# A change to a kernel

A Trainium2 kernel in Tile. Each change is traced through the code before it is run; then its result is given, and at the end why.

## The reference

~~~python
import jax, jax.numpy as jnp
from jax import lax
import numpy as np
D_MODEL = 1024
BATCH = 1
SEQ = 1024
DEPTH = 1
CTX_LEN = 256
GRID_W = 64
D_MIX = 1024
HEAD_DIM = 64
N_Q_HEADS = 8
N_KV_HEADS = 2
Q_PER_KV = N_Q_HEADS // N_KV_HEADS
D_ATTN = N_Q_HEADS * HEAD_DIM
D_KV = N_KV_HEADS * HEAD_DIM
N_GM_GROUPS = 8
GM_GROUP_DIM = 64
D_GM = N_GM_GROUPS * GM_GROUP_DIM
CHUNK = 128
Q_BLOCK = 128
D_IN = D_ATTN + 2 * D_KV + 2 * D_GM
ROPE_THETA = 10000.0
N_EXPERTS = 16
CAPACITY_FACTOR = 2
EXPERT_FF = 2048
EPS = 1e-6
kernel_name = "hybrid_gqa_gmlp_ecmoe_dit_layer"
def rmsnorm(x, g):
    xf = x.astype(jnp.float32)
    y = xf * lax.rsqrt(jnp.mean(xf * xf, axis=-1, keepdims=True) + EPS)
    return (y * g.astype(jnp.float32)).astype(x.dtype)
def adaln(cvec, w_mod, b_mod):
    m = jax.nn.silu(cvec) @ w_mod + b_mod
    return jnp.split(m, 6, axis=-1)
def axial_rope(row, col):
    n_freq = HEAD_DIM // 4
    inv = ROPE_THETA ** (-jnp.arange(n_freq, dtype=jnp.float32) / n_freq)
    ang = jnp.concatenate([row[:, None].astype(jnp.float32) * inv,
                           col[:, None].astype(jnp.float32) * inv], axis=-1)
    return jnp.cos(ang), jnp.sin(ang)
def apply_rope(x, cos, sin):
    shape = (cos.shape[0],) + (1,) * (x.ndim - 3) + (cos.shape[-1],)
    cos = cos.reshape(shape).astype(x.dtype)
    sin = sin.reshape(shape).astype(x.dtype)
    x1, x2 = jnp.split(x, 2, axis=-1)
    return jnp.concatenate([x1 * cos - x2 * sin, x1 * sin + x2 * cos], axis=-1)
def modulate(x, g, shift, scale):
    return rmsnorm(x, g) * (1 + scale) + shift
def split_in_proj(w_in):
    return jnp.split(w_in, [D_ATTN, D_ATTN + 2 * D_KV], axis=1)
def queries(h, w_q, q_gain):
    b, n = h.shape[:2]
    return rmsnorm((h @ w_q).reshape(b, n, N_KV_HEADS, Q_PER_KV, HEAD_DIM), q_gain)
def keys_values(h, w_kv, k_gain):
    b, n = h.shape[:2]
    k, v = jnp.split(h @ w_kv, 2, axis=-1)
    k = rmsnorm(k.reshape(b, n, N_KV_HEADS, HEAD_DIM), k_gain)
    return k, v.reshape(b, n, N_KV_HEADS, HEAD_DIM)
def gqa_attend(q, k, v):
    b, nq = q.shape[:2]
    scale = HEAD_DIM ** -0.5
    def block(qb):
        s = jnp.einsum('bqkgd,bskd->bkgqs', qb, k).astype(jnp.float32) * scale
        p = jax.nn.softmax(s, axis=-1).astype(v.dtype)
        return jnp.einsum('bkgqs,bskd->bqkgd', p, v)
    nb = nq // Q_BLOCK
    qb = jnp.moveaxis(q.reshape(b, nb, Q_BLOCK, N_KV_HEADS, Q_PER_KV, HEAD_DIM), 1, 0)
    o = lax.map(block, qb)
    return jnp.moveaxis(o, 0, 1).reshape(b, nq, D_ATTN)
def spatial_gating(h, w_gm, v_gain, w_s, b_s):
    b, n = h.shape[:2]
    u, vv = jnp.split(jax.nn.gelu(h @ w_gm, approximate=False), 2, axis=-1)
    vv = rmsnorm(vv, v_gain).reshape(b, n // CHUNK, CHUNK, N_GM_GROUPS, GM_GROUP_DIM)
    mixed = jnp.einsum('gij,bcjgd->bcigd', w_s, vv) + b_s.T[:, :, None]
    return u * mixed.reshape(b, n, D_GM)
def expert_choice_ffn(h, w_router, w1, w3, w2):
    n, d = h.shape[1], h.shape[2]
    cap = CAPACITY_FACTOR * n // N_EXPERTS
    aff = jax.nn.softmax((h @ w_router).astype(jnp.float32), axis=-1)
    gate, idx = lax.top_k(jnp.swapaxes(aff, 1, 2), cap)
    xe = jax.vmap(lambda hb, ib: hb[ib])(h, idx)
    hid = jax.nn.silu(jnp.einsum('becd,edf->becf', xe, w1)) * jnp.einsum('becd,edf->becf', xe, w3)
    ye = jnp.einsum('becf,efd->becd', hid, w2) * gate[..., None].astype(h.dtype)
    def scatter(yb, ib):
        return jnp.zeros((n, d), h.dtype).at[ib.reshape(-1)].add(yb.reshape(-1, d))
    return jax.vmap(scatter)(ye, idx)
def hybrid_layer(xl, xc, c, c_ctx, cos, sin, w_mod, b_mod, g_mix, g_ffn, w_in, q_gain, k_gain,
                 v_gain, w_s, b_s, w_out, w_router, w1, w3, w2, update_ctx):
    sh1, sc1, gt1, sh2, sc2, gt2 = [m[:, None, :] for m in adaln(c, w_mod, b_mod)]
    csh1, csc1, cgt1, csh2, csc2, cgt2 = adaln(c_ctx, w_mod, b_mod)
    w_q, w_kv, w_gm = split_in_proj(w_in)
    hl = modulate(xl, g_mix, sh1, sc1)
    hc = modulate(xc, g_mix, csh1, csc1)
    kc, vc = keys_values(hc, w_kv, k_gain)
    ql = apply_rope(queries(hl, w_q, q_gain), cos, sin)
    kl, vl = keys_values(hl, w_kv, k_gain)
    kl = apply_rope(kl, cos, sin)
    k_all = jnp.concatenate([kl, kc], axis=1)
    v_all = jnp.concatenate([vl, vc], axis=1)
    mix_l = jnp.concatenate([gqa_attend(ql, k_all, v_all),
                             spatial_gating(hl, w_gm, v_gain, w_s, b_s)], axis=-1)
    xl_new = xl + gt1 * (mix_l @ w_out)
    xl_new = xl_new + gt2 * expert_choice_ffn(modulate(xl_new, g_ffn, sh2, sc2), w_router, w1, w3, w2)
    if update_ctx:
        qc = queries(hc, w_q, q_gain)
        mix_c = jnp.concatenate([gqa_attend(qc, kc, vc),
                                 spatial_gating(hc, w_gm, v_gain, w_s, b_s)], axis=-1)
        xc = xc + cgt1 * (mix_c @ w_out)
        xc = xc + cgt2 * expert_choice_ffn(modulate(xc, g_ffn, csh2, csc2), w_router, w1, w3, w2)
    return xl_new, xc
def setup_inputs(seed: int = 0) -> dict:
    key = jax.random.key(seed)
    ks = jax.random.split(key, 21)
    f32 = jnp.float32
    L = DEPTH
    def nrm(k, shape, s):
        return jax.random.normal(k, shape, f32) * s
    return {
        "x": nrm(ks[0], (BATCH, SEQ, D_MODEL), 1.0),
        "c": nrm(ks[1], (BATCH, D_MODEL), 1.0),
        "ctx": nrm(ks[2], (BATCH, CTX_LEN, D_MODEL), 1.0),
        "c_ctx": nrm(ks[3], (D_MODEL,), 1.0),
        "w_mod": nrm(ks[4], (L, D_MODEL, 6 * D_MODEL), D_MODEL ** -0.5),
        "b_mod": nrm(ks[5], (L, 6 * D_MODEL), 0.02),
        "g_mix": 1.0 + nrm(ks[6], (L, D_MODEL), 0.02),
        "g_ffn": 1.0 + nrm(ks[7], (L, D_MODEL), 0.02),
        "w_in": nrm(ks[8], (L, D_MODEL, D_IN), D_MODEL ** -0.5),
        "q_gain": 1.0 + nrm(ks[9], (L, HEAD_DIM), 0.02),
        "k_gain": 1.0 + nrm(ks[10], (L, HEAD_DIM), 0.02),
        "v_gain": 1.0 + nrm(ks[11], (L, D_GM), 0.02),
        "w_s": nrm(ks[12], (L, N_GM_GROUPS, CHUNK, CHUNK), CHUNK ** -0.5),
        "b_s": 1.0 + nrm(ks[13], (L, N_GM_GROUPS, CHUNK), 0.02),
        "w_out": nrm(ks[14], (L, D_MIX, D_MODEL), D_MIX ** -0.5),
        "w_router": nrm(ks[15], (L, D_MODEL, N_EXPERTS), D_MODEL ** -0.5),
        "w1": nrm(ks[16], (L, N_EXPERTS, D_MODEL, EXPERT_FF), D_MODEL ** -0.5),
        "w3": nrm(ks[17], (L, N_EXPERTS, D_MODEL, EXPERT_FF), D_MODEL ** -0.5),
        "w2": nrm(ks[18], (L, N_EXPERTS, EXPERT_FF, D_MODEL), EXPERT_FF ** -0.5),
        "g_final": 1.0 + nrm(ks[19], (D_MODEL,), 0.02),
    }
def reference(x, c, ctx, c_ctx, w_mod, b_mod, g_mix, g_ffn, w_in, q_gain, k_gain, v_gain,
              w_s, b_s, w_out, w_router, w1, w3, w2, g_final):
    n_lat = x.shape[1]
    rows = n_lat // GRID_W
    row = jnp.repeat(jnp.arange(rows), GRID_W)
    col = jnp.tile(jnp.arange(GRID_W), rows)
    cos, sin = axial_rope(row, col)
    xl, xc = x, ctx
    for layer in range(DEPTH):
        xl, xc = hybrid_layer(xl, xc, c, c_ctx, cos, sin, w_mod[layer], b_mod[layer], g_mix[layer],
                              g_ffn[layer], w_in[layer], q_gain[layer], k_gain[layer], v_gain[layer],
                              w_s[layer], b_s[layer], w_out[layer], w_router[layer], w1[layer],
                              w3[layer], w2[layer], update_ctx=layer + 1 < DEPTH)
    return rmsnorm(xl, g_final)
_drawn_inputs = setup_inputs
def setup_inputs(seed=0):
    import zlib
    import numpy as np
    out = dict(_drawn_inputs(seed))
    spreads = {}
    factors = {'ctx': 4.481,
     'g_mix': 2.947,
     'g_ffn': 2.778,
     'q_gain': 8.0,
     'k_gain': 8.0,
     'v_gain': 4.111,
     'b_s': 3.405,
     'g_final': 2.832}
    for name, (base, spread) in spreads.items():
        noise = np.random.default_rng([zlib.crc32(name.encode()), seed]).standard_normal(out[name].shape)
        drawn = base * np.exp(spread * noise) if base else spread * noise
        out[name] = __import__('jax').numpy.asarray(drawn.astype(out[name].dtype))
    for name, factor in factors.items():
        out[name] = (out[name] * factor).astype(out[name].dtype)
    return out
~~~

## The kernel

This version passes the check below. Parts that the changes do not touch are left out, as marked.

~~~python
from contextlib import ExitStack
from itertools import chain, cycle
import concourse.bass as bass
import concourse.tile as tile
from concourse import mybir
from concourse._compat import with_exitstack
F32 = mybir.dt.float32
F32R = mybir.dt.float32r
BF = mybir.dt.bfloat16
I32 = mybir.dt.int32
AF = mybir.ActivationFunctionType
OP = mybir.AluOpType
AX = mybir.AxisListType
PSUM = bass.MemoryType.PSUM
P = 128
D = 1024
S = 1024
CTX = 256
NT = S // P
NC = CTX // P
NK = NT + NC
DJ = D // P
HD = 64
NQ = 8
NKV = 2
QPK = NQ // NKV
NE = 16
CAP = 128
FF = 2048
EPS = 1e-6
BIG = 4096.0
def rows(ap, r0, nr, c0, nc_):
    w = ap.shape[-1]
    return bass.AP(tensor=ap.tensor, offset=ap.offset + r0 * w + c0,
                   ap=[[w, P], [P * w, nr // P], [1, nc_]])
def bcast(ap, n):
    return bass.AP(tensor=ap.tensor, offset=ap.offset, ap=[[0, P], [1, n]])
@with_exitstack
def layer(ctx: ExitStack, tc: tile.TileContext, a, out, dbg=None):
    nc = tc.nc
    dbg = dbg or {}
    def pool(name, bufs=1, side=None, **kw):
        return tc.alloc_tile_pool(name=name, bufs=bufs, side=side, reuse_waits="tile", **kw)
# ... lines 44 to 48 left out
    def w_pair():
        return [[whl.tile([P, 2, 512], F32R, name=n) for n in ("whi", "wlo")] for _ in range(2)]
    def w_part(pair, jj):
        return [w[:, jj % 2, :] for w in pair[jj // 2]]
    ident = consts.tile([P, P], F32, name="ident")
    nc.gpsimd.memset(ident, 1.0)
    nc.gpsimd.affine_select(out=ident, in_=ident, compare_op=OP.is_equal, fill=0.0, base=0,
                            pattern=[[-1, P]], channel_multiplier=1)
    sel4 = consts.tile([4, 2], F32, name="sel4")
    nc.vector.tensor_add(sel4, ident[:4, 0:2], ident[:4, 2:4])
    mhalf = consts.tile([P, 20], F32, name="mhalf")
    nc.vector.memset(mhalf, -0.5)
    junk = consts.tile([P, 1], F32, name="junk")
    onec = consts.tile([P, 1], F32, name="onec")
    nc.vector.memset(onec, 1.0)
    def rsqrt_mean(dst, ss, n, w):
        nc.vector.tensor_scalar(dst, ss, 1.0 / n, EPS, op0=OP.mult, op1=OP.add)
        nc.gpsimd.tensor_tensor(dst, dst, mhalf[:, :w], op=OP.pow)
    NV = 32 + 48 + 8
    colv = consts.tile([P, NV], F32, name="colv")
    csil = consts.tile([P, DJ, 2], F32, name="csil")
    c4 = consts.tile([P, DJ, 4], F32R, name="c4")
    modc = consts.tile([P, 16, 2], F32, name="modc")
    modl = consts.tile([P, 32], F32, name="modl")
    B1, B2 = modc[:, 0:8, :], modl[:, 8:16]
    G1 = consts.tile([P, DJ, 2], F32, name="G1")
    G2 = consts.tile([P, DJ], F32, name="G2")
    wr = consts.tile([P, DJ, NE], F32, name="wr")
    brow = consts.tile([P, NE], F32, name="brow")
    affs = consts.tile([P, NT, NE], F32, name="affs")
    gate = consts.tile([P, NE], F32, name="gate")
    idx = consts.tile([P, NE], I32, name="idx")
    mixp = pool("mixp")
    HA = [mixp.tile([P, 2, DJ, P], F32R, name=f"H{i}") for i in range(2)]
    gms = pool("gms")
    def gm_tile(dt):
        return gms.tile([P, 4096], dt, name="gm")
    kvp = pool("kvp")
    K1 = kvp.tile([P, NKV, NK * P], F32R, name="K1")
    V = kvp.tile([P, NK * NKV, HD], F32, name="V")
    cosG, sinG = (kvp.tile([P, NT, 2, 32], F32, name=n) for n in ("cosG", "sinG"))
    QD = [kvp.tile([P, NQ, 2, HD], F32, name="qd")]
    pa = pool("pa", 1)
    HL = [kvp.tile([P, 4, DJ, P], F32R, name="HL0")]
    def h1_tiles(dt):
        return [kvp.tile([P, 4, DJ, P], dt, name=n) for n in ("HL1", "HH1")]
    def h_part(w, t):
        return (HA[t // 2][:, t % 2] if t < 4 else HH1[:, t - 4]) if w == 0 else HL[t // 4][:, t % 4]
    psA = pool("psA", 1, space=PSUM)
    xs = pool("xs", 1, side="right")
    mS = tc.manual_schedule()
    mS.__enter__()
    vecs = xs.tile([NV, P], F32, name="vecs")
# ... lines 102 to 104 left out
    pv = psA.tile([P, 512], F32, name="tp", bufs=3)
# ... lines 106 to 108 left out
    nc.vector.tensor_sub(c4[:, :, 2:4], csil, c4[:, :, 0:2].bitcast(F32))
    def split_to(hi, lo, src, eng=None):
        nc.scalar.copy(hi, src)
        (eng or nc.vector).tensor_tensor(lo, src, hi.bitcast(F32), op=OP.subtract)
    XS = {}
    gm4 = gm_tile(F32)
    def x_load(kt):
        XS[kt] = gm4[:, (kt - 4) * D:(kt - 3) * D] if 4 <= kt < 8 else xs.tile(
            [P, D], F32, name="x", bufs=4)
        nc.sync.dma_start(XS[kt], a["x"][kt * P:(kt + 1) * P, :] if kt < NT else
                          a["ctx"][(kt - NT) * P:(kt - NT + 1) * P, :])
    def x_prep(kt):
        x = XS[kt]
        jk = xs.tile([P, D], BF, name="jk")
        r = xs.tile([P, 1], F32, name="r", bufs=3)
        nc.scalar.activation(jk, x, AF.Square, accum_out=r)
        rsqrt_mean(r, r, D, 1)
        yield
        nc.vector.tensor_scalar(x, x, r, None, op0=OP.mult)
        yield
    def x_steps(kts):
        gs = [x_prep(kt) for kt in kts]
        next(gs[0])
        for g, g2 in zip(gs, gs[1:] + [iter(())]):
            next(g2, None)
            yield
            next(g)
            yield
    def modulate(g, n, j):
        i = 1 if g == 2 else 0
        pt = psA.tile([P, 512], F32, name="tp", bufs=3)[:, :n * P]
        for t in range(n):
            nc.tensor.transpose(pt[:, t * P:(t + 1) * P], XS[g * 4 + t][:, j * P:(j + 1) * P], ident)
        h = xs.tile([P, 512], F32, name="h", bufs=2)[:, :n * P]
        pv, hv = (w.rearrange("p (t c) -> p t c", t=n) for w in (pt, h))
        parts = [(slice(0, 2), HA[0]), (slice(2, 4), HA[1])] if g == 0 else [(slice(0, n), HH1 if g == 1 else HHC)]
        for t, hi in parts:
            nc.scalar.activation(hi[:, :, j, :], pv[:, t], AF.Identity, scale=G1[:, j, i:i + 1], bias=B1[:, j, i:i + 1])
        nc.vector.tensor_scalar(h, pt, G1[:, j, i:i + 1], B1[:, j, i:i + 1], op0=OP.mult, op1=OP.add)
        for t, hi in parts:
            nc.vector.tensor_sub(HL[g][:, t, j, :], hv[:, t], hi[:, :, j, :].bitcast(F32))
    def kv_group(g, side, steps):
        n = 2 if g == 2 else 4
        ps = [psA.tile([P, 512], F32, name="pj", bufs=4) for _ in range(n)]
        modulate(g, n, 0)
        modulate(g, n, 1)
        if g == 0:
            split_to(*wkv2, rkv[:, 2:4, :])
        for j in range(DJ):
            if j + 2 < DJ:
                modulate(g, n, j + 2)
            for t in range(n):
                hh = (HHC[:, t] if g == 2 else h_part(0, g * 4 + t))[:, j, :]
                hl = HL[g][:, t, j, :]
                nc.tensor.matmul(ps[t][:, :256], hh, wkv[j // 4][0][:, j % 4, :], start=(j == 0), stop=False)
                nc.tensor.matmul(ps[t][:, :256], hh, wkv[j // 4][1][:, j % 4, :], start=False, stop=False)
                nc.tensor.matmul(ps[t][:, :256], hl, wkv[j // 4][0][:, j % 4, :], start=False, stop=(j == DJ - 1))
            for _ in range(steps):
                next(side, None)
        for t in range(n):
            kt = g * 4 + t
            nc.scalar.copy(kraw[:, kt], ps[t][:, :128].rearrange("p (g d) -> p g d", g=NKV))
            nc.scalar.copy(V[:, kt * NKV:(kt + 1) * NKV], ps[t][:, 128:256].rearrange("p (g d) -> p g d", g=NKV))
    pm1 = psA.tile([P, 512], F32, name="pk", bufs=1)[:, :32].rearrange("p (b i) -> p b i", i=2)
    wraw = [rawp.tile([P, 4, 512], F32, name="raw") for _ in range(2)]
# ... lines 174 to 176 left out
    wraw += [rawp.tile([P, 4, 512], F32, name="raw") for _ in range(2)]
    CB = (2, 3, 0, 1)
    def mod_load(n):
        nc.sync.dma_start(wraw[n], rows(a["w_mod"], n % 2 * 512, 512, CB[n // 2] * 512, 512))
    def mod_rows(n):
        jh = n % 2
        if jh == 0:
            XS["pr"] = psA.tile([P, 512], F32, name="pj", bufs=4)
# ... lines 185 to 189 left out
        for jj in range(4):
# ... lines 191 to 194 left out
            nc.tensor.matmul(pr[:4, :], c4[:, j, :], wh, start=(j == 0), stop=False)
            nc.tensor.matmul(pr[:4, :], c4[:, j, :], wl, start=False, stop=(j == DJ - 1))
    def mod_columns(n, pr):
        mr = xs.tile([P, 512], F32, name="h", bufs=2)[:4]
        nc.vector.tensor_copy(mr, pr[:4, :])
        for b in range(4):
            nc.tensor.matmul(pm1[:, CB[n] * 4 + b, :], mr[:, b * P:(b + 1) * P], sel4, start=True, stop=True)
# ... lines 202 to 210 left out
    for n in range(8):
        mod_rows(n)
        if n == 2:
            pv = psA.tile([P, 512], F32, name="tp", bufs=3)
            nc.tensor.transpose(pv[:, :NV], vecs, ident[:NV, :NV])
            nc.vector.tensor_copy(colv, pv[:, :NV])
            gmixc, gffnc, bmodc, bsc = colv[:, 16:24], colv[:, 24:32], colv[:, 32:80], colv[:, 80:88]
        if n % 2 == 0 and n:
            mod_columns(n // 2 - 1, pr)
        pr = XS["pr"]
# ... lines 221 to 227 left out
    wkv = w_pair()
    xst = x_steps(range(4))
    next(xst)
    mod_columns(3, pr)
    for _ in range(2):
        next(xst)
    nc.vector.tensor_tensor(modc, pm1, bmodc[:, :16].unsqueeze(2).to_broadcast([P, 16, 2]), op=OP.add)
    nc.vector.scalar_tensor_tensor(G1, modc[:, 8:16, :], 1.0, gmixc.unsqueeze(2).to_broadcast([P, DJ, 2]),
                                   op0=OP.add, op1=OP.mult)
    for _ in xst:
# ... lines 238 to 240 left out
    wraw = [rawp.tile([P, 4, 512], F32, name="raw") for _ in range(2)]
# ... lines 242 to 244 left out
    def w_steps():
        for jh in range(2):
            for jj in range(4):
                split_to(*w_part(wb[jh], jj), wraw[jh][:, jj, :], nc.gpsimd)
                yield
    wkv2 = wkv[1]
    wkv = [[w.rearrange("p a b -> p (a b)").rearrange("p (j c) -> p j c", j=4) for w in h] for h in wkv]
    cosT, sinT = (pa.tile([P, NT, 32], F32, name=n) for n in ("cosT", "sinT"))
    qgb = pa.tile([P, 2, 32], F32, name="qgb")
    kgb = pa.tile([P, HD], F32, name="kgb")
    vgb = pa.tile([P, 512], F32, name="vgb")
    wsT = pa.tile([P, 8, P], F32, name="wsT")
    kraw = pa.tile([P, NK, NKV, HD], F32, name="kraw")
    for kt in (8, 9):
        x_load(kt)
    hl1, HH1 = h1_tiles(F32R)
    HL.append(hl1)
    kv_group(0, x_steps(range(4, 8)), 1)
    ws = chain(x_steps((8, 9)), w_steps())
    kv_group(1, ws, 1)
    gmc = gm_tile(F32R).rearrange("p (i t j c) -> p i t j c", i=2, t=2, j=DJ)
    HHC = gmc[:, 0]
    HL.append(gmc[:, 1])
    kv_group(2, ws, 1)
# ... lines 269 to 274 left out
    wsr = pq_.tile([P, 8, P], F32, name="kr")
    nc.sync.dma_start(wsr, a["w_s"].rearrange("g i j -> i g j"))
    NS = 3 * NT
    C0 = (768 + 512, 768, 0)
    plan = {}
    def at(s, k, f, *args):
        plan.setdefault((s, k), []).append((f, args))
    wst = [wb, [None, None], [None, None]]
    wrest = rawp.tile([P, 4, 512], F32, name="raw")
    def w_load(n, jh, jj):
        r0 = jh * 512 + jj * P
        nc.sync.dma_start(wrest[:, jj, :], a["w_in"][r0:r0 + P, C0[n]:C0[n] + 512])
    def w_split(n, jh, jj):
        if jj == 0:
            wst[n][jh] = w_pair()
        split_to(*w_part(wst[n][jh], jj), wrest[:, jj, :], nc.vector if jh and jj % 2 == 0 else nc.gpsimd)
    for n in (1, 2):
        s0 = (n - 1) * NT
# ... lines 293 to 297 left out
    wg = rawp.tile([P, 4, 512], F32, name="raw")
    gs = {}
    def g_load(n):
        if n < 64:
            cb, j = divmod(n, DJ)
            nc.sync.dma_start(wg[:, n % 4, :], a["w_mod"][j * P:(j + 1) * P, 2048 + cb * 512:2560 + cb * 512])
    def g_unit(n):
        cb, j = divmod(n, DJ)
        if n < 64:
            if j == 0:
                gs[cb] = pq_.tile([P, 512], F32, name="g", bufs=2)
# ... lines 309 to 313 left out
        if j == 2 and cb:
            gs["pm"] = psA.tile([P, 512], F32, name="pk", bufs=1)
            for b_ in range(4):
                nc.tensor.matmul(gs["pm"][:, b_:b_ + 1], gs[cb - 1][:, b_ * P:(b_ + 1) * P], onec, start=True, stop=True)
        if j == 4 and cb:
            c = (cb - 1) * 4
            nc.vector.tensor_tensor(modl[:, c:c + 4], gs["pm"][:, :4], bmodc[:, 16 + c:20 + c], op=OP.add)
# ... lines 321 to 331 left out
    def k_norm(step):
        kv = kraw.rearrange("p t g d -> p (t g) d")
        if step == 0:
            ks["big"] = pq_.tile([P, NK, NKV, HD], F32, name="big")
            ks["ss"] = pq_.tile([P, NK * NKV], F32, name="kss")
# ... lines 337 to 345 left out
        if step == 4:
            ks["kr"] = pq_.tile([P, NT, NKV * 2, 32], F32, name="kr")
# ... lines 348 to 360 left out
    def k_pair(t2, step):
        if step == 0:
            kd = ks["kd"] = pq_.tile([P, 2, NKV, 2, HD], F32, name="vp")
# ... lines 364 to 367 left out
        if step == 1:
            pk = psA.tile([P, 512], F32, name="tp", bufs=3)
# ... lines 370 to 384 left out
    def ws_transposed():
        for h in range(2):
            pw = psA.tile([P, 512], F32, name="tp", bufs=3)
            for g in range(4):
                nc.tensor.transpose(pw[:, g * P:(g + 1) * P], wsr[:, h * 4 + g, :], ident)
            nc.scalar.copy(wsT[:, h * 4:h * 4 + 4, :], pw.rearrange("p (g i) -> p g i", g=4))
# ... lines 391 to 393 left out
    def v_norm(t):
        vg = vst[t] = pq_.tile([P, 512], F32, name="vv", bufs=2)
        nc.scalar.activation(vg, ps[t], AF.Gelu)
        sq = pq_.tile([P, 512], BF, name="jk")
        r = vst["r", t] = pq_.tile([P, 1], F32, name="r", bufs=2)
        nc.scalar.activation(sq, vg, AF.Square, accum_out=r)
        rsqrt_mean(r, r, 512, 1)
    def v_gain(t):
        if t % 2 == 0:
            vst["vp"] = pq_.tile([P, 8, 2, 64], F32, name="vp")
        nc.vector.scalar_tensor_tensor(vst["vp"][:, :, t % 2, :], vst[t].rearrange("p (g d) -> p g d", g=8),
                                       vst["r", t], vgb.rearrange("p (g d) -> p g d", g=8), op0=OP.mult, op1=OP.mult)
    def v_mix(t, hf):
        pm = vst["pm", hf] = psA.tile([P, 512], F32, name="tp", bufs=3).rearrange("p (g s d) -> p g s d", g=4, s=2)
        for gg in range(4):
            nc.tensor.matmul(pm[:, gg], wsT[:, hf * 4 + gg, :], vst["vp"][:, hf * 4 + gg], start=True, stop=True)
    def v_bias(t, hf):
        for s_ in range(2):
            nc.vector.tensor_tensor(
                gmall[t + s_].rearrange("p (g d) -> p g d", g=8)[:, hf * 4:hf * 4 + 4, :], vst["pm", hf][:, :, s_, :],
                bsc[:, hf * 4:hf * 4 + 4].unsqueeze(2).to_broadcast([P, 4, 64]), op=OP.add)
    for t in range(NT):
        at(t + 1, 0, v_norm, t)
        at(t + 1, 4, v_gain, t)
        if t % 2:
            for hf in range(2):
                at(t + 2, hf, v_mix, t - 1, hf)
                at(t + 2, 2 + hf, v_bias, t - 1, hf)
    gmt = gm_tile(F32)
    gmall = [gmt[:, t * 512:(t + 1) * 512] for t in range(NT)]
    def u_gate(s):
        u = pq_.tile([P, 512], F32, name="vv", bufs=2)
        nc.scalar.activation(u, ps[s], AF.Gelu)
        nc.gpsimd.tensor_tensor(gmall[s - NT], gmall[s - NT], u, op=OP.mult)
    for s in range(NT, 2 * NT):
        at(s + 1, 4 if s == NT else 0, u_gate, s)
    qall = []
    def q_tables():
        g = qgb[:, None].to_broadcast([P, NT, 2, 32])
        nc.gpsimd.tensor_tensor(cosG, cosT.unsqueeze(2).to_broadcast([P, NT, 2, 32]), g, op=OP.mult)
        nc.gpsimd.tensor_tensor(sinG, sinT.unsqueeze(2).to_broadcast([P, NT, 2, 32]), g, op=OP.mult)
    at(14, 7, q_tables)
    qst = {}
    def q_norm(t):
        if t == 0:
            qst["tmp"] = pq_.tile([P, NK, NKV, HD], F32, name="big").rearrange("p t g d -> p (t g d)")
        sq = qst["tmp"][:, :512]
        nc.scalar.activation(sq, ps[2 * NT + t], AF.Square)
        ss = qst["ss", t] = kvp.tile([P, NQ], F32, name="ss", bufs=2)
        nc.vector.tensor_reduce(out=ss, in_=sq.rearrange("p (h d) -> p h d", h=NQ), axis=AX.X, op=OP.add)
        rsqrt_mean(ss, ss, HD, NQ)
    def q_gain(t):
        if t < NT - 1:
            qn = pq_.tile([P, NQ, HD], F32, name="vv", bufs=2)
        else:
            qn = pb_.tile([P, 512], F32, name="pf", bufs=4).rearrange("p (h d) -> p h d", h=NQ)
# ... lines 450 to 458 left out
    def q_rotate(t):
        qn = qst[t]
        xv = qn.rearrange("p h (s i) -> p h s i", s=2)
        if t % 4 == 0:
            w = mixp.tile([P, 2048], F32, name=f"H{t // 4}")
            qall.extend(w[:, i * 512:(i + 1) * 512] for i in range(4))
        dv = qall[t].rearrange("p (h s i) -> p h s i", h=NQ, s=2)
        ts = qst["tmp"][:, 512:1024] if t < NT - 1 else pb_.tile([P, 512], F32, name="pf", bufs=4)
# ... lines 467 to 479 left out
    def small_loads():
        nc.sync.dma_start(qgb.rearrange("p s i -> p (s i)"), bcast(a["q_gain"], HD))
        nc.sync.dma_start(wr, a["w_router"].rearrange("(j p) e -> p j e", p=P))
    at(10, 0, small_loads)
    hflat = [w.rearrange("p t j c -> p (t j c)") for w in (HL[0], HL[1], HH1)]
    K2 = hflat[0][:, :2560].rearrange("p (g k) -> p g k", g=NKV)
    QAB = [[hflat[0][:, 2560:3072], hflat[0][:, 3072:3584]], [hflat[0][:, 3584:], hflat[1][:, 3584:]]]
    VH, VL = (hflat[i][:, :(1 + 2 * NK * NKV) * HD] for i in (1, 2))
    def k_second(g):
        nc.scalar.copy(K2[:HD, g], K1[:HD, g])
    def k_ones():
        nc.gpsimd.memset(K2[HD:].bitcast(F32), 1.0 / HD)
    def exp_table():
        nc.scalar.activation(junk, onec, AF.Exp)
    def v_ones():
        for w, val in ((VH, 1.0), (VL, 0.0)):
            w = w.rearrange("p (b d) -> p b d", d=HD)
            nc.gpsimd.memset(w[:, ::2, :].bitcast(F32), val)
    def v_split():
        hi, lo = (w.rearrange("p (b d) -> p b d", d=HD)[:, 1::2, :] for w in (VH, VL))
        split_to(hi, lo, V)
    at(17, 1, exp_table)
    at(20, 1, k_ones)
# ... lines 503 to 506 left out
    HORD = (0, 2, 1, 3)
    U = {}
    def head(u, psum, tags):
        ptile = lambda k: psum.tile([P, 512], F32, name=tags[k][0], bufs=tags[k][1])
# ... lines 511 to 521 left out
        QA, QB = QAB[0][u % 2], QAB[1][u % 2]
# ... lines 523 to 525 left out
        mx = kvp.tile([P, QPK, 3], F32, name="mx", bufs=2)
# ... lines 527 to 543 left out
        m4 = kvp.tile([P, QPK], F32, name="m4", bufs=2)
# ... lines 545 to 553 left out
    def head0(n):
        for _ in range(n):
            next(h0, None)
# ... lines 557 to 559 left out
    for s in range(NS):
        n, t = divmod(s, NT)
        p = ps[s] = psA.tile([P, 512], F32, name="pj", bufs=4)
        hh, hl = h_part(0, t), h_part(1, t)
        for j in range(DJ):
            hi, lo = w_part(wst[n][j // 4], j % 4)
            nc.tensor.matmul(p, hh[:, j, :], hi, start=(j == 0), stop=False)
            nc.tensor.matmul(p, hh[:, j, :], lo, start=False, stop=False)
            nc.tensor.matmul(p, hl[:, j, :], hi, start=False, stop=(j == DJ - 1))
            for f, args in plan.pop((s, j), ()):
                f(*args)
# ... lines 571 to 573 left out
    for _ in h0:
# ... lines 575 to 581 left out
    def dump(name, tl):
        if name in dbg:
            nc.gpsimd.dma_start(dbg[name], tl)
    psB = pool("psB", 1, space=PSUM)
    gt1b = pb_.tile([P, D], F32, name="gt1b")
    def gate_row(psum, dst, c0, hf):
        pb = psum.tile([P, 512], F32, name="tp", bufs=2)
        for jj in range(4):
            j = c0 + hf * 4 + jj
            nc.tensor.transpose(pb[:, jj * P:(jj + 1) * P], modl[:, j:j + 1].to_broadcast([P, P]), ident)
        nc.scalar.copy(dst[:, hf * 512:(hf + 1) * 512], pb)
    def gates():
        nc.vector.scalar_tensor_tensor(G2, modl[:, 16:24], 1.0, gffnc, op0=OP.add, op1=OP.mult)
        pr = psB.tile([P, 512], F32, name="tp", bufs=2)
        for j in range(DJ):
            nc.tensor.matmul(pr[:, :NE], B2[:, j:j + 1].to_broadcast([P, P]), wr[:, j, :], start=(j == 0),
                             stop=(j == DJ - 1))
        nc.vector.tensor_copy(brow, pr[:, :NE])
        nc.vector.tensor_tensor(wr, wr, G2.unsqueeze(2).to_broadcast([P, DJ, NE]), op=OP.mult)
        yield
        for hf in range(2):
            gate_row(psB, gt1b, 0, hf)
            yield
    def scores(u, kt):
        QA, QB = U[u]
        g = u % NKV
        pst = psB.tile([P, 512], F32, name="st", bufs=2)
        nc.tensor.matmul(pst, K1[:, g, kt * P:(kt + 1) * P], QA, start=True, stop=False)
        nc.tensor.matmul(pst, K2[:, g, kt * P:(kt + 1) * P], QB, start=False, stop=True)
        pf = pb_.tile([P, 512], F32, name="pf", bufs=4)
        nc.scalar.activation(pf, pst, AF.Exp, scale=HD ** -0.5)
        ph = pb_.tile([P, 512], F32R, name="ph", bufs=LAG + 1)
        if kt in PH_ACT or (u == 0 and kt == 0):
            nc.scalar.copy(ph, pf)
        else:
            nc.vector.tensor_copy(ph, pf)
        pl = pb_.tile([P, 512], F32R, name="pl", bufs=LAG + 1)
        (nc.vector if kt in PL_DVE else nc.gpsimd).tensor_tensor(pl, pf, ph.bitcast(F32), op=OP.subtract)
        return ph, pl
    def values(u, k, ph, pl):
        t, g = divmod(u, NKV)
        if k == 0:
            U["po", u] = psB.tile([P, 512], F32, name="po", bufs=2)
        po = U["po", u]
        b = (k * NKV + g) * 2 * HD
        for o, blk in enumerate((slice(b + HD, b + 3 * HD), slice(b, b + 2 * HD))):
            sl = slice(o * 256, (o + 1) * 256)
            for n, (st, mv) in enumerate(((VH, ph), (VL, ph), (VH, pl))):
                nc.tensor.matmul(po[:, sl], st[:, blk], mv[:, sl], start=(k == 0 and o == 0 and n == 0),
                                 stop=(k == NK - 1 and n == 2), skip_group_check=True)
        if k == NK - 1:
            del U["po", u], U[u]
            rec = pb_.tile([P, 256], F32, name="rec", bufs=1)
# ... lines 635 to 641 left out
    def w_out(cb, jh, later=None):
        raw = rawp.tile([P, 4, 512], F32, name="raw")
# ... lines 644 to 653 left out
        else:
            later.append(raw)
    wlast = []
    NU = NT * NKV
    LAG = 5
    PL_DVE, PH_ACT = (), (0, 2, 4, 5, 6, 8)
    parts = {}
    nxt = iter(())
    side = chain(gates(), w_out(0, 0), w_out(0, 1), w_out(1, 0), w_out(1, 1, wlast))
    CT, CP = {}, {"ps": psB}
    def c_load(t, step):
        if step == 0:
            CT["x", t] = CP["p"].tile([P, D], F32, name="xr", bufs=3)
            nc.sync.dma_start(CT["x", t], a["x"][t * P:(t + 1) * P, :])
        if step == 1:
            if t:
                mh, ml = (CP["p"].tile([P, DJ, P], F32R, name=n, bufs=2) for n in ("mh", "ml"))
            else:
                m0 = rawp.tile([P, 2, DJ, P], F32R, name="raw")
                mh, ml = m0[:, 0], m0[:, 1]
            CT["m", t] = mh, ml
            split_to(mh[:, :4, :], ml[:, :4, :], qall[t].rearrange("p (j t) -> p j t", j=4), nc.gpsimd)
        if step == 2:
            CT["g"] = CP["ps"].tile([P, 512], F32, name="tp", bufs=2)
# ... lines 678 to 684 left out
    C_AT = 12
    for i in range(NU * NK + LAG):
        u, kt = divmod(i, NK)
        if i < NU * NK:
            if kt == 0:
                nxt = head(u + 1, psB, (("tp", 2), ("ap", 2))) if u + 1 < NU else iter(())
            parts[i] = scores(u, kt)
            for _ in range(3 if kt < NK - 1 else 99):
                if next(nxt, 0) == 0:
                    break
        if u >= 3 and i % 6 == 0:
            next(side, None)
        if i == LAG + NK:
            with tc.issue_after(U["rec"].ins):
                q_rotate(NT - 1)
        if i >= LAG:
            values(*divmod(i - LAG, NK), *parts.pop(i - LAG))
        if i >= NU * NK - C_AT and (i - NU * NK + C_AT) % 2 == 0 and i < NU * NK - C_AT + 8:
            c_load(0, 1 + (i - NU * NK + C_AT) // 2)
    for _ in side:
# ... lines 705 to 717 left out
    w4 = [raw4.tile([P, 4, 512], F32R, name="raw") for _ in range(2)]
    wob[1][1] = [[w[:, h * 2:h * 2 + 2, :] for w in w4] for h in range(2)]
    upper = pc_.tile([P, P], BF, name="upper")
    nc.gpsimd.memset(upper, 1.0)
    nc.gpsimd.affine_select(out=upper, in_=upper, compare_op=OP.is_gt, fill=0.0, base=0,
                            pattern=[[1, P]], channel_multiplier=-1)
    ones_bf = pc_.tile([P, P], BF, name="ones_bf")
    nc.vector.memset(ones_bf, 1.0)
    slots = rt.tile([P, CAP], F32, name="slots")
    nc.gpsimd.iota(slots, pattern=[[1, CAP]], base=-int(BIG), channel_multiplier=0,
                   allow_small_or_imprecise_dtypes=True)
    info = rt.tile([P, NT, NE, 5], BF, name="info")
    pos = rt.tile([P, NT, NE], F32, name="pos")
    for t in range(NT):
        nc.vector.memset(info[:, t, :, 0:1], float(t))
    pio = pc_.tile([P, 1], F32, name="pio")
    nc.gpsimd.iota(pio, pattern=[[0, 1]], base=0, channel_multiplier=1, allow_small_or_imprecise_dtypes=True)
    nc.vector.tensor_copy(info[:, :, :, 1], pio[:, :, None].to_broadcast([P, NT, NE]))
    def cleaners(x, n):
        d = n // 2
        while d:
            y = pc_.tile([NE, CAP], F32, name="bit", bufs=4)
            xv, yv = (v.rearrange("e (b s d) -> e b s d", s=2, d=d) for v in (x, y))
            nc.vector.tensor_tensor(yv[:, :, 0, :], xv[:, :, 0, :], xv[:, :, 1, :], op=OP.max)
            nc.vector.tensor_tensor(yv[:, :, 1, :], xv[:, :, 0, :], xv[:, :, 1, :], op=OP.min)
            x = y
            d //= 2
            yield
        return x
    TOP = {}
    def sort_chunk(t, src):
        h = CAP // 2
        l = pc_.tile([NE, CAP], F32, name="l", bufs=2)
# ... lines 751 to 759 left out
        x = pc_.tile([NE, CAP], F32, name="bit", bufs=4)
# ... lines 761 to 764 left out
        if 0 < t < NT - 1:
            y = pc_.tile([NE, CAP], F32, name="bit", bufs=4)
# ... lines 767 to 769 left out
        if t < NT - 1:
            y = pc_.tile([NE, CAP], F32, name="top", bufs=2)
# ... lines 772 to 775 left out
    def c_proj(t, cb, j):
        if j == 0:
            CT["ps", cb] = psC.tile([P, 512], F32, name="pj", bufs=3)
        ps, (mh, ml) = CT["ps", cb], CT["m", t]
        hi, lo = w_part(wob[cb][j // 4], j % 4)
        nc.tensor.matmul(ps, mh[:, j, :], hi, start=(j == 0), stop=False)
        nc.tensor.matmul(ps, mh[:, j, :], lo, start=False, stop=False)
        nc.tensor.matmul(ps, ml[:, j, :], hi, start=False, stop=(j == DJ - 1))
    def c_half(t, cb):
        if cb == 0:
            CT["sq", t] = pc_.tile([P, 4], F32, name="sq", bufs=3)
        xh_ = CT["x", t][:, cb * 512:(cb + 1) * 512]
        nc.vector.tensor_add(xh_, CT["ps", cb], xh_)
        jk = pc_.tile([P, 512], BF, name="jk", bufs=1)
        nc.scalar.activation(jk, xh_, AF.Square, accum_out=CT["sq", t][:, cb:cb + 1])
    def c_mean(t, cb):
        sq = CT["sq", t]
        if cb == 0:
            nc.vector.tensor_scalar(sq[:, 0:1], sq[:, 0:1], 1.0, D * EPS, op0=OP.mult, op1=OP.add)
        else:
            nc.vector.tensor_scalar(sq[:, 1:2], sq[:, 1:2], sq[:, 0:1], 1.0 / D, op0=OP.add, op1=OP.mult)
            nc.gpsimd.tensor_tensor(sq[:, 2:3], sq[:, 1:2], mhalf[:, :1], op=OP.pow)
    def c_norm(t):
        xr = CT["x", t]
        nc.sync.dma_start(acc[t * P:(t + 1) * P, :], xr)
        xn = pc_.tile([P, D], F32, name="xn", bufs=2)
        if t == NT - 1:
            nc.scalar.mul(xn, xr, CT["sq", t][:, 2:3])
        else:
            nc.gpsimd.tensor_scalar(xn, xr, CT["sq", t][:, 2:3], None, op0=OP.mult)
        nc.sync.dma_start(xn2d[t * P:(t + 1) * P, :], xn)
    def c_turn(t, hf):
        CT["t"] = psC.tile([P, 512], F32, name="tp", bufs=2)
        for jj in range(4):
            nc.tensor.transpose(CT["t"][:, jj * P:(jj + 1) * P],
                                CT["x", t][:, (hf * 4 + jj) * P:(hf * 4 + jj + 1) * P], ident)
    def c_copy(t):
        CT["xT"] = pc_.tile([P, 4, P], F32, name="xT", bufs=2)
        nc.scalar.copy(CT["xT"], CT["t"].rearrange("p (j t) -> p j t", j=4))
    def c_logits(t, hf):
        if hf == 0:
            CT["pl", t] = psC.tile([P, 512], F32, name="pr", bufs=3)
        for jj in range(4):
            j = hf * 4 + jj
            nc.tensor.matmul(CT["pl", t][:, :NE], CT["xT"][:, jj, :], wr[:, j, :], start=(j == 0), stop=(j == DJ - 1))
    def c_soft(t, step):
        if step == 0:
            CT["lg"] = lg = pc_.tile([P, NE], F32, name="lg", bufs=2)
            CT["st"] = st = pc_.tile([P, 4], F32, name="stt", bufs=2)
# ... lines 825 to 831 left out
        if step == 2:
            CT["pT"] = psC.tile([P, 512], F32, name="pr", bufs=3)
            nc.tensor.transpose(CT["pT"][:NE, :P], affs[:, t, :], ident)
        if step == 3:
            dst = pc_.tile([NE, CAP], F32, name="adst", bufs=2)
            nc.vector.tensor_copy(dst, CT["pT"][:NE, :P])
            CT["run"] = chain(CT["run"], sort_chunk(t, dst))
    def c_sort(n):
        for _ in range(n):
            next(CT["run"], None)
    pools = {"raw1": rawp, "raw2": raw2, "raw4": raw4, "pe": pe_, "gt": gtp}
    r1, r2, r3, r4, r5 = (((f"raw{k}", "raw"),) for k in range(1, 6))
    ONCE = {3: (("pe", "thl"), ("pe", "ye")), 12: (("gt", "gt2b"), ("pe", "xc")), 16: (("pd", "xa"),)}
    FIRST = (r1, r1, r2, r2, r2, r3, r3, r3, r3, r4, r4)
    TURN = (r1, r1, r2, r5, r5, r5, r2, r2, r3, r3, r3, r3, r4, r4)
    SIZE = {r1: 2, r2: 3, r3: 4, r4: 2, r5: 3}
    NQT = NE * 4
    BLK, HALF = [], []
# ... lines 850 to 861 left out
    NB = len(BLK)
    BLK += [rows(acc, k * 256, 256, 0, D) for k in range(NT // 2)]
    raws, after = {}, {}
    PLACE = [ONCE.get(n) for n in range(len(BLK))]
# ... lines 866 to 873 left out
    after = {k: [n for p, n in after if p == k] for k, _ in after}
    early, mid, late, behind = ([n for n in after[None] if any(p in ps for p, _ in PLACE[n])] for ps in (
        ("raw1", "raw2", "pe"), ("raw3",), ("raw4", "pd"), ("raw5",)))
    def load(n, gate=None):
        if n >= len(BLK):
            return
        ts = [pools[p].tile([P, 4 // len(PLACE[n]), 512], F32, name=nm) for p, nm in PLACE[n]]
        if gate is not None:
            gate(ts[0][:, 0, 0:1], 0.0)
        flat = lambda t: t.rearrange("p a b -> p (a b)")
        tls = ts if n != NB - 1 else [ts[0][:, hf * 2:hf * 2 + 2, :] for hf in range(2)]
        m = BLK[n].shape[1] // len(tls)
        for k, tl in enumerate(tls):
            nc.sync.dma_start(flat(tl).rearrange("p (j c) -> p j c", j=m), BLK[n][:, k * m:(k + 1) * m, :])
        raws[n] = ts if len(ts) == 2 else [ts[0][:, hf * 2:hf * 2 + 2, :] for hf in range(2)]
# ... lines 889 to 892 left out
    SORTS = (2, 2, 2, 2, 2, 1, 1, 1, 1, 2, 2, 2, 2, 1, 2, 1)
    TAIL = (2, 3, 3, 1, 3, 2, 1, 99)
# ... lines 895 to 913 left out
    def free_mix():
        gms.release()
        mixp.release()
        pools["raw3"] = pool("raw3", 4)
# ... lines 918 to 931 left out
    for _ in CT["run"]:
        pass
    S3, F = TOP["x"], TOP["f"]
    def parts(dst3, src):
        t1 = pc_.tile([P, NT, NE], F32, name="pos2")
        nc.vector.tensor_copy(dst3[:, :, :, 2], src)
        nc.vector.tensor_sub(t1, src, dst3[:, :, :, 2])
        nc.vector.tensor_copy(dst3[:, :, :, 3], t1)
        nc.vector.tensor_sub(t1, t1, dst3[:, :, :, 3])
        nc.vector.tensor_copy(dst3[:, :, :, 4], t1)
    parts(info, affs)
    mm = pc_.tile([NE, CAP + 1], F32, name="mm")
# ... lines 944 to 946 left out
    vstar = pc_.tile([NE, 1], F32, name="vstar")
    nc.vector.tensor_reduce(out=vstar, in_=mm, axis=AX.X, op=OP.max)
    pth = psC.tile([P, 512], F32, name="pr", bufs=3)
    nc.tensor.transpose(pth[:, 0:NE], vstar.to_broadcast([NE, P]), ident[:NE, :NE])
    ge = pc_.tile([P, NT, 2, NE], BF, name="ge")
# ... lines 952 to 954 left out
    pp_ = psC.tile([P, 512], F32, name="pr", bufs=3)
    pn = psC.tile([P, 512], F32, name="pr", bufs=3)
# ... lines 957 to 964 left out
    above = pc_.tile([P, 1, NE], F32, name="above")
    nc.vector.tensor_copy(above[:, 0, :], pn[:, :NE])
    pos2 = pc_.tile([P, NT, NE], F32, name="pos2")
# ... lines 968 to 977 left out
    sel = rt.tile([P, NE, 5], F32, name="sel")
    pools.update(raw5=raw5, pd=pd)
    for nm, n in (("xa", 2 * D), ("xb", 2 * D), ("xe", D), ("s", 512), ("row", 2 + NT)):
        pd.tile([P, n], F32, name=nm)
    pairs = {}
    LP = 1
    def split(m, eng=None):
        if m < len(HALF):
            n, hf = HALF[m][:2]
            pairs[m] = [whl.tile([P, 2, 512], F32R, name=nm) for nm in ("whi", "wlo")]
# ... lines 988 to 1006 left out
    CH = {}
    def choose(e, step):
        if step == 0:
            CH["oh"] = rt.tile([P, NT, CAP], BF, name="oh", bufs=1)
            nc.vector.tensor_tensor(CH["oh"], slots[:, None, :].to_broadcast([P, NT, CAP]),
                                    pos[:, :, e:e + 1].to_broadcast([P, NT, CAP]), op=OP.is_equal)
        if step == 1:
            px = CH["px"] = psD.tile([P, 512], F32, name="tp", bufs=2)
# ... lines 1015 to 1022 left out
    XE, G = {}, {}
    def gather(e):
        G["xe"] = pd.tile([P, D], F32, name="xe", bufs=1)
        nc.gpsimd.indirect_dma_start(out=G["xe"], out_offset=None, in_=xn2d,
                                     in_offset=bass.IndirectOffsetOnAxis(ap=idx[:, e:e + 1], axis=0))
    def x_turn(e, hf):
        if hf == 0:
            t = pd.tile([P, 2, DJ, P], F32R, name="xa" if e % 2 else "xb")
            XE[e] = t[:, 0], t[:, 1]
        G["pt", hf] = psD.tile([P, 512], F32, name="tp", bufs=2)
        for jj in range(4):
            nc.tensor.transpose(G["pt", hf][:, jj * P:(jj + 1) * P],
                                G["xe"][:, (hf * 4 + jj) * P:(hf * 4 + jj + 1) * P], ident)
    def x_scale(hf):
        G["xf", hf] = (rt.tile([P, 512], F32, name="oh") if hf else G["xe"][:, :512]).rearrange("p (j t) -> p j t", j=4)
        for jj in range(4):
            j, p = hf * 4 + jj, G["pt", hf][:, jj * P:(jj + 1) * P]
            if hf:
                nc.vector.tensor_scalar(G["xf", hf][:, jj, :], p, G2[:, j:j + 1], B2[:, j:j + 1], op0=OP.mult, op1=OP.add)
            else:
                nc.scalar.activation(G["xf", hf][:, jj, :], p, AF.Identity, scale=G2[:, j:j + 1], bias=B2[:, j:j + 1])
    def x_split(e, hf):
        hs = slice(hf * 4, hf * 4 + 4)
        split_to(XE[e][0][:, hs, :], XE[e][1][:, hs, :], G["xf", hf])
    def silu(i):
        s = G["s"] = pd.tile([P, 512], F32, name="s", bufs=1)
        nc.scalar.activation(s, PS[i][0], AF.Silu)
    def hidden(i):
        nc.vector.tensor_mul(G["s"], G["s"], PS[i][1])
    def h_turn(i):
        G["ph"] = psD.tile([P, 512], F32, name="tp", bufs=2)
        for k in range(4):
            nc.tensor.transpose(G["ph"][:, k * P:(k + 1) * P], G["s"][:, k * P:(k + 1) * P], ident)
    def h_high(i):
        t = pe_.tile([P, 2, 4, P], F32R, name="thl" if i < NQT - 1 else "ye")
        G["th", i], G["tl", i] = t[:, 0], t[:, 1]
        nc.scalar.copy(G["th", i], G["ph"].rearrange("p (j t) -> p j t", j=4))
    def h_low(i):
        nc.vector.tensor_sub(G["tl", i], G["ph"].rearrange("p (j t) -> p j t", j=4), G["th", i].bitcast(F32))
    def y_scale(e, cb):
        if cb == 0:
            G["ye"] = pe_.tile([P, D], F32, name="ye")
        sl = slice(cb * 512, (cb + 1) * 512)
        nc.vector.scalar_tensor_tensor(G["ye"][:, sl], PY[e][cb], gate[:, e:e + 1], G["gt2b"][:, sl], op0=OP.mult, op1=OP.mult)
    def y_add(e):
        nc.gpsimd.indirect_dma_start(out=acc, out_offset=bass.IndirectOffsetOnAxis(ap=idx[:, e:e + 1], axis=0),
                                     in_=G["ye"], in_offset=None, compute_op=OP.add)
    def last_rows():
        G["gf"] = pd.tile([P, D], F32, name="xe", bufs=1)
        nc.gpsimd.dma_start(G["gf"], bcast(a["g_final"], D))
        io = rt.tile([P, 512], F32, name="oh", bufs=1)
        nc.gpsimd.iota(io, pattern=[[1, 512]], base=0, channel_multiplier=0, allow_small_or_imprecise_dtypes=True)
        row = G["row"] = pd.tile([P, 2 + NT], F32, name="row")
# ... lines 1076 to 1078 left out
        G["oh"] = pd.tile([P, 2, NT, P], F32R, name="xb")[:, 0]
# ... lines 1080 to 1082 left out
    def g_row(hf):
        if hf == 0:
            G["gt2b"] = gtp.tile([P, D], F32, name="gt2b")
        gate_row(psD, G["gt2b"], 24, hf)
    plan = {}
    PS, PY = {}, {}
# ... lines 1089 to 1093 left out
        steps = ((i, 9), (i, 11), (i + 1, 0), (i + 1, 2)) if i < NQT - 1 else ((i, 7), (i, 8), (i, 9), (i, 9))
# ... lines 1095 to 1114 left out
    WA, WB, WC = 10, 3, 8
    def warm(n):
        pw = psD.tile([P, 512], F32, name="tp", bufs=2)
        for _ in range(n):
            nc.tensor.matmul(pw, XE["w"][:, 0, :P], XE["w"][:, 0, :], start=True, stop=True)
# ... lines 1120 to 1126 left out
    LA = 4
    k, now, ahead = 0, 0, 6
    for h, (n, hf, i, w, part) in enumerate(HALF):
# ... lines 1130 to 1139 left out
        if w == "w2":
            e, q = divmod(i - 1, 4)
            if q == 0 and part == 0:
                PY[e] = [psD.tile([P, 512], F32, name=f"py{c}", bufs=1) for c in range(2)]
# ... lines 1144 to 1151 left out
        else:
            if w == "w1" and part == 0:
                PS[i] = [psD.tile([P, 512], F32, name=f"p{c}", bufs=2) for c in (1, 3)]
# ... lines 1155 to 1165 left out
    yp = [whl.tile([P, 2, 512], F32R, name=nm) for nm in ("whi", "wlo")]
# ... lines 1167 to 1172 left out
    AHEAD = (3, 4, 5, 6, 7)
    def z_add(t, cb, eng):
        z = zs[t] = raws[NB + t // 2][t % 2].rearrange("p a b -> p (a b)")
        pz = psD.tile([P, 512], F32, name="tp" if eng is nc.gpsimd else ("p1", "p3")[cb], bufs=2)
        for w in range(2):
            nc.tensor.matmul(pz, G["oh"][:, t, :], yp[w][:, cb, :], start=(w == 0), stop=(w == 1))
        zc = z[:, cb * 512:(cb + 1) * 512]
        if eng is nc.gpsimd:
            pool_, nm = ((rt, "oh"), (pe_, "thl"), (pe_, "xc"))[t % 3]
            pc = pool_.tile([P, 512], F32, name=nm)
            nc.scalar.copy(pc, pz)
            pz = pc
        eng.tensor_tensor(zc, pz, zc, op=OP.add)
    def z_square(t):
        jk = pd.tile([P, D], BF, name="s", bufs=1)
        rs[t] = G["row"][:, 2 + t:3 + t]
        nc.scalar.activation(jk, zs[t], AF.Square, accum_out=rs[t])
    def z_norm(t):
        z, r = zs[t], rs[t]
        nc.vector.scalar_tensor_tensor(z, z, r, G["gf"], op0=OP.mult, op1=OP.mult)
        nc.sync.dma_start(out[t * P:(t + 1) * P, :], z)
# ... lines 1194 to 1209 left out
_INS = {"x": (S, D), "c": (D,), "ctx": (CTX, D), "c_ctx": (D,), "w_mod": (D, 6 * D), "b_mod": (6 * D,),
# ... lines 1211 to 1213 left out
def _tables(np):
    inv = np.float32(10000.0) ** (-np.arange(16, dtype=np.float32) / np.float32(16))
    n = np.arange(S)
    ang = np.concatenate([(n // 64).astype(np.float32)[:, None] * inv,
                          (n % 64).astype(np.float32)[:, None] * inv], axis=1).astype(np.float32)
    lay = lambda t: np.ascontiguousarray(t.astype(np.float32).reshape(NT, P, 32).transpose(1, 0, 2))
    return {"cos_t": lay(np.cos(ang)), "sin_t": lay(np.sin(ang))}
def kernel(**inputs):
# ... lines 1222 to 1228 left out
    for name, v in host.items():
        arrays[f"in_{name}_dram"] = v
        aps[name] = nc.dram_tensor(f"in_{name}_dram", v.shape, mybir.dt.from_np(v.dtype), kind="ExternalInput").ap()
    out = nc.dram_tensor("out_0_dram", (S, D), F32, kind="ExternalOutput").ap()
# ... lines 1233 to 1237 left out
~~~

## The check

Each version is built for the chip and then run in the instruction-level simulator with its race detector on. The run must end, and the outputs must be finite and agree with the reference within bounds. A version can fail by a data race, a semaphore race, a deadlock, NaN or inf, wrong values, a read of memory that it has not written, or a refusal by the build. The simulator fills memory that was never written with NaN and refuses most reads of bytes that still belong to an earlier tile. Tile gives a tile its slot at its first write; tiles of one tag take their slots in the order in which the code first writes them, while other ready work may be reordered; a deadlock over slots is found when the kernel is built.

## Change 1, to the kernel above

~~~diff
--- before.py
+++ after.py
@@ -141,7 +141,7 @@
             nc.tensor.transpose(pt[:, t * P:(t + 1) * P], XS[g * 4 + t][:, j * P:(j + 1) * P], ident)
         h = xs.tile([P, 512], F32, name="h", bufs=2)[:, :n * P]
         pv, hv = (w.rearrange("p (t c) -> p t c", t=n) for w in (pt, h))
-        parts = [(slice(0, 2), HA[0]), (slice(2, 4), HA[1])] if g == 0 else [(slice(0, n), HH1 if g == 1 else HHC)]
+        parts = [(slice(0, 2), HA[0]), (slice(2, 4), HA[1])] if g == 0 else [(slice(0, n), HH1 if g == 1 else HHC[0])]
         for t, hi in parts:
             nc.scalar.activation(hi[:, :, j, :], pv[:, t], AF.Identity, scale=G1[:, j, i:i + 1], bias=B1[:, j, i:i + 1])
         nc.vector.tensor_scalar(h, pt, G1[:, j, i:i + 1], B1[:, j, i:i + 1], op0=OP.mult, op1=OP.add)
@@ -150,15 +150,21 @@
     def kv_group(g, side, steps):
         n = 2 if g == 2 else 4
         ps = [psA.tile([P, 512], F32, name="pj", bufs=4) for _ in range(n)]
-        modulate(g, n, 0)
-        modulate(g, n, 1)
         if g == 0:
+            modulate(g, n, 0)
+            modulate(g, n, 1)
             split_to(*wkv2, rkv[:, 2:4, :])
         for j in range(DJ):
             if j + 2 < DJ:
                 modulate(g, n, j + 2)
+            elif g < 2:
+                if g == 1 and j + 2 == DJ:
+                    gmc = gm_tile(F32R).rearrange("p (i t j c) -> p i t j c", i=2, t=2, j=DJ)
+                    HHC.append(gmc[:, 0])
+                    HL.append(gmc[:, 1])
+                modulate(g + 1, 4 if g == 0 else 2, j + 2 - DJ)
             for t in range(n):
-                hh = (HHC[:, t] if g == 2 else h_part(0, g * 4 + t))[:, j, :]
+                hh = (HHC[0][:, t] if g == 2 else h_part(0, g * 4 + t))[:, j, :]
                 hl = HL[g][:, t, j, :]
                 nc.tensor.matmul(ps[t][:, :256], hh, wkv[j // 4][0][:, j % 4, :], start=(j == 0), stop=False)
                 nc.tensor.matmul(ps[t][:, :256], hh, wkv[j // 4][1][:, j % 4, :], start=False, stop=False)
@@ -259,12 +265,10 @@
         x_load(kt)
     hl1, HH1 = h1_tiles(F32R)
     HL.append(hl1)
+    HHC = []
     kv_group(0, x_steps(range(4, 8)), 1)
     ws = chain(x_steps((8, 9)), w_steps())
     kv_group(1, ws, 1)
-    gmc = gm_tile(F32R).rearrange("p (i t j c) -> p i t j c", i=2, t=2, j=DJ)
-    HHC = gmc[:, 0]
-    HL.append(gmc[:, 1])
     kv_group(2, ws, 1)
     xs.release()
     pq_ = pool("pq", 1, side="right")
~~~

### Trace

1. The diff, hunk by hunk.
 - `modulate`: the g == 2 destination becomes `HHC[0]` in place of `HHC`.
 - `kv_group` head: `modulate(g, n, 0)` and `modulate(g, n, 1)` now run only for g == 0.
 - `kv_group` loop: at j = 6 and 7 for g < 2, `modulate(g + 1, 4 or 2, j + 2 - DJ)` is called, which uses tags `tp` (3 banks) and `h` (2 slots) and writes HH1/HL[1] or HHC[0]/HL[2]. At g == 1, j == 6 the tile `gmc` of tag `gm` is created, and its halves are appended to `HHC` and `HL`.
 - Matmul operand: `HHC[0][:, t]`.
 - Caller: `HHC = []` is set before group 0, and the old `gmc` block between groups 1 and 2 is gone.

2. Names and indices. `HH1` and `hl1` are bound before `kv_group(0, ...)`, and `HL.append(hl1)` has made HL[1]. At group 1, j = 6, the appends run before `modulate(2, 2, 0)`, so HHC[0] and HL[2] exist with shape [P, 2, DJ, P]. `HHC[0]` in `parts` is evaluated only for g == 2. The early column indices are 6 + 2 - 8 = 0 and 7 + 2 - 8 = 1. In groups 1 and 2 the j loop supplies columns 2 to 7 through `modulate(g, n, j + 2)`. Every column is written once per group. This closes.

3. Does the moved `gm` tile collide with `gm4`? Tag `gm` has one slot, and `gm4` holds XS[4..7] as `gm4[:, (kt - 4) * D:(kt - 3) * D]`. The last readers of XS[4..7] are the transposes of `modulate(1, 4, 7)`, issued at j = 5 of group 1 because j + 2 = 7. The first write of `gmc` is in `modulate(2, 2, 0)` at j = 6. The old tile's last reader is therefore coded before the new tile's first write, so the slot can be handed over without a cycle.

4. PSUM and `h` rotation. The early modulates take a `tp` bank, and each is drained by its own `scalar.activation` and `vector.tensor_scalar`. The accumulators are on `pj`, a different tag with 4 slots. The next group's `ps` tiles are requested only after the previous group's copies have been coded. One `h` tile is consumed by the `tensor_sub` of the same call. No tile waits on a later one, so no cycle appears here.

5. HH1/HL1 are first written in group 0, j = 6, instead of at the start of group 1. If `rkv` sits in an earlier tile of those tags (its definition is left out), its printed reader `split_to(*wkv2, rkv[:, 2:4, :])` comes before the j loop, so that printed reader is ahead of the move.

6. Are the x tiles of the next group normalised when read early? `modulate` transposes `XS[g * 4 + t]`. For group 1 the tiles are 4 to 7, scaled by `nc.vector.tensor_scalar(x, x, r, None, op0=OP.mult)` in the second part of `x_prep`. The side generator for group 0 is a fresh `x_steps(range(4, 8))`, with steps = 1. It is advanced by `next(side, None)` after the matmuls of each j.

7. Running that generator by hand, one call per j:
 - call 1 (after j = 0): `next(gs[0])` starts tile 4 (Square, rsqrt), then tile 5 is started; yield.
 - call 2 (j = 1): tile 4 scaled.
 - call 3 (j = 2): tile 6 started.
 - call 4 (j = 3): tile 5 scaled.
 - call 5 (j = 4): tile 7 started.
 - call 6 (j = 5): tile 6 scaled.
 - call 7 (j = 6): `next(g2, None)` on the empty iterator; yield with no work.
 - call 8 (j = 7): tile 7 scaled.

8. `modulate(1, 4, 0)` is issued at the top of j = 6, after calls 1 to 6, when tiles 4, 5 and 6 are scaled and tile 7 is not. `modulate(1, 4, 1)` is issued at the top of j = 7, after call 7, which does nothing for tile 7. Both transposes for t = 3 read `XS[7][:, 0:128]` and `XS[7][:, 128:256]` before the write that scales tile 7. Before the change both calls ran at the head of group 1, after call 8.

9. Could the dependency tracking mend this? The transpose precedes the scaling write in program order, so Tile records write-after-read: the scaling waits for the transpose. The order is enforced, and it is the wrong order. There is no race, and the bytes are the loaded raw x, so there is no NaN or unwritten read. Columns j = 2 to 7 of tile 7 are read in group 1 after call 8 and are correct.

10. The same question for group 2. `ws` begins with `x_steps((8, 9))`: call 1 starts tiles 8 and 9, call 2 scales 8, call 3 is empty, call 4 scales 9 (after j = 3). `modulate(2, 2, 0)` at j = 6 comes after both. The ctx factor 4.481 would have made an error large there, but this place is in order. Calls 5 to 8 are `w_steps`, in the same number as before.

11. Size of the fault. For tokens 896 to 1023, 256 of 1024 features enter as `x * G1 + B1` without the factor 1/rms. With x of unit normal draws over 1024 elements, the rms spreads by about 1/sqrt(2048) = 2.2 % per token, with the largest of 128 near 6 %. That is about 1 % relative error in h for those tokens. The wrong HH1[:, 3] and HL[1][:, 3] feed K and V in group 1, and through `h_part(0, t)` and `h_part(1, t)` also the later projections for Q, u and v.

12. Does the check see this? The q and k gains are about 8 each, so after rmsnorm |q| and |k| are about 64 and logits q·k/8 have a spread near 64. A 1 % change in k moves a logit by roughly half a unit or more, with the softmax nearly an argmax. V errs directly. The residual stream then feeds `lax.top_k` expert choice, where small score changes can swap a selected token and change whole rows. The exact bound is not printed, but the kernel's hi/lo F32R splitting shows that errors far below 1 % were worth paying for.

13. Weighing. Steps 2 to 5 close for names, slots and banks, and step 10 closes for group 2. Step 8 is certain on every schedule: tile 7's first two column blocks are transposed before it is normalised, and the result is finite but wrong. The forecast is a build and run that complete, with outputs beyond the bounds; the small remaining chance of passing is that the bounds are loose enough to hold a per-cent error on one tile of tokens.

Verdict before the run: it gives wrong values (chance of passing: 7 in 100).

### Result

The version gave wrong values.

~~~text
output 0 (1, 1024, 1024): relative error 2.693e-02 (under 2e-2 is asked for); farthest at (0, 384, 455): -0.11884597688913345 for -7.740915298461914
~~~

## Trying a fix

Step 8 names this fault: columns 0 and 1 of tile 7 are transposed unscaled. Step 12's path through K, V and top_k can reach row 384, outside tokens 896 to 1023, giving 2.693e-02 against 2e-2. Calls 7 and 8 must precede `modulate(1, 4, 0)`.

~~~diff
--- before.py
+++ after.py
@@ -159,4 +159,7 @@
                 modulate(g, n, j + 2)
             elif g < 2:
+                if g == 0:
+                    for _ in side:
+                        pass
                 if g == 1 and j + 2 == DJ:
                     gmc = gm_tile(F32R).rearrange("p (i t j c) -> p i t j c", i=2, t=2, j=DJ)
~~~

At j = 6 of group 0 the loop makes calls 7 and 8, so tile 7 is scaled before its first transpose; later `next` calls find `side` empty. Group 1 keeps its shared `ws` pace, and tiles 8 and 9 are already scaled there. No tile is added; only one vector instruction moves earlier, after its Square and rsqrt. The remaining risk is a second value fault in left-out lines. Chance of passing: 92 in 100.

The patched version passed the check.

The run confirms that making calls 7 and 8 before the first early transpose is enough for the check; the patched version was not run on a chip. The patch cures the fault and keeps all moved calls and the moved `gmc` tile. It gives up the spacing of tile 7's scaling after the group 0 matmuls of `j` = 7. A larger step count for group 0 alone is another place to mend.

## Why change 1 failed

Tile keeps the written order of a read and a later write to the same bytes, so a generator step must be made before the read that needs its write. In the original kernel `modulate(1, 4, 0)` and `modulate(1, 4, 1)` ran at the head of group 1, after all eight steps of group 0, and that protected tile 7. The written order is the fault, so on a chip too the transposes would read the unscaled columns.

The trace in hindsight. Steps 7 and 8 decided it, by counting the generator's calls. The result settles the doubt in steps 12 and 13 about whether the bounds would hold the error. The patched version keeps the moved `gmc` block and the early writes of HH1, so the passing run bears out steps 3 and 5 there too. Step 5 rested on the left-out definition of `rkv`, and step 9's loaded raw x on left-out calls of `x_load`.

To carry over. When a read is moved earlier past a generator that is advanced a fixed number of times per trip, count the calls made before the new place and compare them with the call that finishes each tile it reads, the last tile above all.
